# A change to a kernel

A Trainium2 kernel in raw Bass. Each change is traced through the code before it is run; then its result is given, and at the end why.

## The inputs

From the reference program:

~~~python
D_MODEL = 1024
BATCH = 1
SEQ = 1024
DEPTH = 1
DEC_BATCH = 8
DEC_SEQ = 16
PAST_LEN = 256
CHUNK = 64
HEAD_DIM = 64
ATTN_SCALE = HEAD_DIM ** -0.5
NEG_INF = -1e30
EPS = 1e-6
A_HEADS = 8
A_WIDTH = A_HEADS * HEAD_DIM
A_BACK_CHUNKS = 8
A_PAST = A_BACK_CHUNKS * CHUNK
A_BAND = (A_BACK_CHUNKS + 1) * CHUNK
REL_CLIP = 256
REL_SIZE = (CHUNK - 1) + REL_CLIP + 1
B_HEADS = 8
B_KV_HEADS = 2
B_GROUP = B_HEADS // B_KV_HEADS
B_WIDTH = B_HEADS * HEAD_DIM
B_KV_WIDTH = B_KV_HEADS * HEAD_DIM
B_WINDOW = 128
B_BACK_CHUNKS = B_WINDOW // CHUNK
B_PAST = B_BACK_CHUNKS * CHUNK
B_BAND = (B_BACK_CHUNKS + 1) * CHUNK
MIX_WIDTH = A_WIDTH + B_WIDTH
IN_WIDTH = 3 * A_WIDTH + B_WIDTH + 2 * B_KV_WIDTH
PEER_HEADS = 8
N_KEYS = 128
N_EXPERTS = N_KEYS * N_KEYS
PEER_TOPK = 16
D_KEY = 256
D_HALF = D_KEY // 2
PEER_BLOCK = 128
kernel_name = "hymba_chunk_band_swa_peer_stream_step"
_drawn_inputs = setup_inputs
def setup_inputs(seed: int = 0) -> dict:
    key = jax.random.key(seed)
    ks = jax.random.split(key, 20)
    f32 = jnp.float32
    la = min(A_PAST, PAST_LEN)
    lb = min(B_WINDOW, PAST_LEN)
    def nrm(k, shape, scale):
        return jax.random.normal(k, shape, f32) * scale
    return {
        "x_prompt": nrm(ks[0], (BATCH, SEQ, D_MODEL), 1.0),
        "x_sample": nrm(ks[1], (DEC_BATCH, DEC_SEQ, D_MODEL), 1.0),
        "cache_a_k": nrm(ks[2], (DEPTH, DEC_BATCH, la, A_HEADS, HEAD_DIM), 1.0),
        "cache_a_v": nrm(ks[3], (DEPTH, DEC_BATCH, la, A_HEADS, HEAD_DIM), 1.0),
        "cache_b_k": nrm(ks[4], (DEPTH, DEC_BATCH, lb, B_KV_HEADS, HEAD_DIM), 1.0),
        "cache_b_v": nrm(ks[5], (DEPTH, DEC_BATCH, lb, B_KV_HEADS, HEAD_DIM), 1.0),
        "norm1_g": 1.0 + nrm(ks[6], (DEPTH, D_MODEL), 0.02),
        "w_in": nrm(ks[7], (DEPTH, D_MODEL, IN_WIDTH), D_MODEL ** -0.5),
        "rel_bias": nrm(ks[8], (DEPTH, A_HEADS, REL_SIZE), 0.1),
        "sinks": nrm(ks[9], (DEPTH, B_HEADS), 0.5),
        "out_norm_a_g": 1.0 + nrm(ks[10], (DEPTH, A_WIDTH), 0.02),
        "out_norm_b_g": 1.0 + nrm(ks[11], (DEPTH, B_WIDTH), 0.02),
        "w_out": nrm(ks[12], (DEPTH, MIX_WIDTH, D_MODEL), MIX_WIDTH ** -0.5),
        "norm2_g": 1.0 + nrm(ks[13], (DEPTH, D_MODEL), 0.02),
        "w_query": nrm(ks[14], (DEPTH, D_MODEL, PEER_HEADS * D_KEY), D_MODEL ** -0.5),
        "sub_keys": nrm(ks[15], (DEPTH, PEER_HEADS, 2, N_KEYS, D_HALF), D_HALF ** -0.5),
        "expert_u": nrm(ks[16], (DEPTH, N_EXPERTS, D_MODEL), D_MODEL ** -0.5),
        "expert_v": nrm(ks[17], (DEPTH, N_EXPERTS, D_MODEL), PEER_HEADS ** -0.5),
        "norm_f_g": 1.0 + nrm(ks[18], (D_MODEL,), 0.02),
    }
def setup_inputs(seed=0):
    import zlib
    import numpy as np
    out = dict(_drawn_inputs(seed))
    spreads = {}
    factors = {'out_norm_a_g': 9.629, 'out_norm_b_g': 9.61, 'norm2_g': 8.95, 'norm_f_g': 8.414}
    for name, (base, spread) in spreads.items():
        noise = np.random.default_rng([zlib.crc32(name.encode()), seed]).standard_normal(out[name].shape)
        drawn = base * np.exp(spread * noise) if base else spread * noise
        out[name] = __import__('jax').numpy.asarray(drawn.astype(out[name].dtype))
    for name, factor in factors.items():
        out[name] = (out[name] * factor).astype(out[name].dtype)
    return out
~~~

## The kernel

This version passes the check below. Parts that the changes do not touch are left out, as marked.

~~~python
import concourse.bass as bass
from concourse import mybir
from concourse.alu_op_type import AluOpType as ALU
from contextlib import ExitStack
F32 = mybir.dt.float32
U32 = mybir.dt.uint32
BF16 = mybir.dt.bfloat16
ACT = mybir.ActivationFunctionType
AX_X = mybir.AxisListType.X
P = 128
D = 1024
KD = D // P
HD = 64
H = 8
AW = H * HD
NT_PROMPT = 8
NT = 9
W_IN = 3 * AW + AW + 4 * HD
A_BLK = 5
A_KEYS = A_BLK * P
B_KEYS = 2 * P
STREAMS = 8
FR = 16
# ... lines 24 to 54 left out
select_length = sum(STEP_LENGTH[s[0]] for s in SELECTION)
before = 0
# ... lines 57 to 65 left out
for s in SELECTION:
    slot = 0
    while spent >= sum(FIRST_SHARE[:slot + 1]) and slot < 7:
        slot += 1
    FIRST_AT.setdefault(slot, []).append(s)
    spent += STEP_LENGTH[s[0]]
ARENA = 56000
# ... lines 73 to 80 stand in the diff
S_KEYS = S_B.stop
class Chain:
    def __init__(self, eng, sem):
        self.eng, self.sem, self.n = eng, sem, 0
# ... lines 85 to 91 left out
    def pass_on(self):
        self.eng.sem_inc(self.sem, 1)
# ... lines 94 to 97 left out
def invert_rms(dve, ch, r, squares, tmp, width):
    v, q = tmp[:, 0, :], tmp[:, 1, :]
    ch.mark(dve.tensor_scalar(v, squares, 1.0 / width, EPS, ALU.mult, ALU.add))
    ch.mark(dve.reciprocal(r, r))
    ch.settle()
    ch.mark(dve.tensor_tensor(q, r, r, ALU.mult))
    ch.settle()
    ch.mark(dve.tensor_tensor(q, q, v, ALU.mult))
    ch.settle()
    ch.mark(dve.tensor_scalar(q, q, -0.5, 1.5, ALU.mult, ALU.add))
    ch.settle()
# ... lines 109 to 115 stand in the diff
    ctx = ExitStack()
    with ctx:
        def sem(name):
            return ctx.enter_context(nc.semaphore(name))
        PS = ctx.enter_context(nc.psum_tensor("PS", [P, 8, 512], F32))
# ... lines 121 to 137 left out
        w_in_sb = carve(KD, W_IN)
        w_query_sb = arena_t[:, 0:KD * 2048].rearrange("p (a b) -> p a b", a=KD)
        subk_sb = arena_t[:, KD * 2048:KD * 2048 + 16 * P].rearrange("p (a b) -> p a b", a=16)
        shared_top = top[0]
        RING_AT = shared_top
        w_out_sb = carve(KD, D)
# ... lines 144 to 165 left out
        oT = carve(KD, P)
        qT = carve(KD * P + FR)
# ... lines 168 to 170 left out
        g1_sb = carve(KD)
        g_ab_sb = carve(KD)
# ... lines 173 to 175 left out
        rstd = carve(3)
# ... lines 177 to 184 left out
        v_0, vb_0, vb_1 = carve(AW), carve(P), carve(P)
        top[0] += 3
        ROWS_AT = top[0]
        x_sb = [carve(D), carve(D), x_2]
        z = carve(Z_IN)
        xT = carve(KD, P)
        sc = [carve(A_KEYS) for _ in range(4)]
        xn = carve(KD, P)
        v_ring = [v_0] + [carve(AW) for _ in range(V_RING - 1)]
        vb_ring = [vb_0, vb_1, carve(P)]
        xn_flat = xn.rearrange("p a b -> p (a b)")
        PT, OA, OB, OB_SAMPLE, SSQ, UNIT = 4, 6, 2, 7, 5, 7
        Q_FIRST, K_FIRST = 2, 3
        const_in = sem("const_in")
        g1_in = sem("g1_in")
        w_in_in = [sem(f"w_in_in{c}") for c in range(5)]
        w_out_in = sem("w_out_in")
        x_in = [sem(f"x_in{p}") for p in range(3)]
        masks = sem("masks")
        pool_chain = sem("pool_chain")
# ... lines 205 to 212 stand in the diff
        kv_stored = sem("kv_stored")
        qkT_psum = sem("qkT_psum")
        qT_ready = sem("qT_ready")
# ... lines 216 to 311 left out
        ACC, Q_BANK, K_BANK = 0, 6, 7
# ... lines 313 to 348 left out
        def xb(n):
            b = 2 + 2 * (n % 2)
            return PS[:, b:b + 2, :].rearrange("p a b -> p (a b)")
# ... lines 352 to 363 stand in the diff
                sp.dma_start(sink_sb[:, 0:H], sinks[0:1, :].broadcast_to([P, H])).then_inc(const_in, 16)
                sp.dma_start(sink_sb[:, H:H + 2], sink_rows).then_inc(const_in, 16)
                sp.dma_start(bias_a_sb, bias_a).then_inc(const_in, 16)
                sp.dma_start(bias_b_sb, bias_b).then_inc(const_in, 16)
                sp.dma_start(w_out_sb, w_out.rearrange("(k p) n -> p k n", p=P)).then_inc(w_out_in, 16)
                def store_kv(t):
                    sp.wait_ge(z_ready, 5 * t + 5)
                    sample = t == NT_PROMPT
                    rows = slice(0, P) if sample else slice((t - 4) * P, (t - 3) * P)
                    sp.dma_start((ak_s if sample else ak_p)[rows, :], z[:, AW:2 * AW]).then_inc(kv_stored, 16)
                    sp.dma_start((av_s if sample else av_p)[rows, :], v_ring[t % V_RING]).then_inc(kv_stored, 16)
                    if t >= NT_PROMPT - 1:
                        sp.dma_start(bk_s if sample else bk_p, z[:, 3 * AW:Z_IN]).then_inc(kv_stored, 16)
                        sp.dma_start(bv_s if sample else bv_p, vb_ring[t % VB_RING]).then_inc(kv_stored, 16)
                def store_h(t):
                    sp.wait_ge(h_ready, 4 * t + 4)
                    sp.dma_start(h_dram[t * P:(t + 1) * P, :], x_sb[t % 3]).then_inc(h_stored, 16)
                    sp.wait_ge(h_stored, 16 * t + 16)
                def load_keys(b):
                    q = cache_k_in[b % 2]
                    sp.dma_start(ckT_sb[b % 2].rearrange("p a b -> p (a b)"), ckT[b * P:(b + 1) * P, :]).then_inc(q, 16)
                    sp.dma_start(ckbT_sb[b % 2], ckbT[b * P:(b + 1) * P, :]).then_inc(q, 16)
                def load_values(b):
                    q, fr = cache_v_in[b % 2], slice(b * FR, (b + 1) * FR)
                    sp.dma_start(cv_sb[b % 2], cv[b * CA:(b + 1) * CA, :].rearrange("(a p) c -> p a c", p=P)).then_inc(q, 16)
                    sp.dma_start(cvb_sb[b % 2], cvb[b * P:(b + 1) * P, :]).then_inc(q, 16)
# ... lines 390 to 402 left out
                for t in range(NT_PROMPT):
                    if t >= 4:
                        store_kv(t)
                    if t >= 1:
                        store_h(t - 1)
# ... lines 408 to 413 stand in the diff
                sp.dma_start(bias_s_sb, bias_s).then_inc(bias_s_in, 16)
                load_keys(0)
# ... lines 416 to 419 left out
                sp.wait_ge(qkT_psum, 4 * NT)
                sp.dma_start(g2_bc, g2[0:1, :].broadcast_to([P, D])).then_inc(g2_in, 16)
# ... lines 422 to 431 left out
                sp.dma_start(gf_bc, gf[0:1, :].broadcast_to([P, D])).then_inc(gf_in, 16)
                for t in range(NT):
                    if t + 1 < NT:
                        spread(t + 1)
                    if t >= 1:
                        store(t - 1)
                        if t + 2 < NT:
# ... lines 439 to 441 left out
                store(NT - 1)
                sp.wait_ge(y_stored, 16 * NT)
            @block.gpsimd
            def _(pool):
# ... lines 446 to 448 left out
                pool.memset(eps, EPS).then_inc(ident_ready, 1)
                pool.wait_ge(ident_ready, 1)
# ... lines 451 to 456 stand in the diff
                pool.wait_ge(masks, 2)
                pool.wait_ge(const_in, 16 * 5)
                pool.memset(bias_a_sb[0:64, :, A_KEYS - 64:A_KEYS], NEG).then_inc(masks, 1)
# ... lines 460 to 465 stand in the diff
                pool.dma_start(subk_sb.rearrange("p a b -> p (a b)"), subk).then_inc(w_query_ready, 16)
                pool.wait_ge(kv_stored, 16 * 14)
# ... lines 468 to 476 left out
                for c in range(3):
                    if c:
                        pool.wait_ge(pick_ready, c)
                    rows = slice(32 * c, 32 * c + 32)
                    pool.affine_select(out=pick[rows, :], in_=pick[rows, :], compare_op=ALU.not_equal, fill=1.0,
                                       base=0, pattern=[[-1, 32]], channel_multiplier=1).then_inc(pick_ready, 1)
                pool.wait_ge(pick_ready, 3)
                for t in range(NT):
                    pool.wait_ge(routed, t + 1)
                    for o in range(SLOTS):
# ... lines 487 to 489 left out
                        if n == 0:
                            pool.wait_ge(do_psum, STREAMS)
                            pool.wait_ge(ssq_psum, NT)
                        if n == RING - FIRST_BLOCK:
                            pool.wait_ge(wo_psum, 4 * NT)
# ... lines 495 to 501 left out
            def _(act):
                def norm(t):
# ... lines 504 to 531 stand in the diff
                        act.mul(qT[:, 4 * P * half:4 * P * (half + 1)], PS[:, bank, :], SCALE).then_inc(qT_ready, 1)
                def exps(t, m):
                    w = width(t, m)
# ... lines 535 to 542 left out
                def evacuate(t, m):
                    w = min(width(t, m), 4 * P)
                    for h in range(2):
                        act.wait_ge(pT_psum, 16 * t + 2 * m + h + 1)
                        act.wait_ge(o_psum, 8 * t + m)
                        act.copy(pT[:, h, 0:w // P, :].rearrange("p a b -> p (a b)"), PS[:, PT + h, 0:w]).then_inc(pT_ready, 1)
                def evacuate_own(t, m):
                    act.wait_ge(own_psum, owns(8 * t + m))
                    act.copy(pT[:, :, A_BLK - 1, :], PS[:, PT, 0:2 * P].rearrange("p (a b) -> p a b", a=2))\
                       .then_inc(own_ready, 1)
# ... lines 553 to 559 stand in the diff
                        act.wait_ge(wo_psum, 4 * t)
                    half = slice(4 * g, 4 * g + 4)
                    act.copy(oT[:, half, :].rearrange("p a b -> p (a b)"), PS[:, bank, :]).then_inc(oT_ready, 1)
                    act.wait_ge(oT_ready, 2 * t + g + 1)
                    squares_of = xn if t < NT_PROMPT else sq_s
                    act.activation(squares_of[:, half, :], oT[:, half, :], ACT.Square).then_inc(sq_ready, 1)
                def out_rms(t):
                    act.wait_ge(sso_ready, t + 1)
                    act.activation(rstd[:, 1:3], ss[:, 1:3], ACT.Sqrt, bias=eps, scale=1.0 / AW).then_inc(rmso_ready, 1)
                def stream(b):
                    for r in range(2):
                        s = sc_s[2 * (b % 2) + r]
                        for g, cols in enumerate((S_A, S_B)):
                            c = 4 * (b % 2) + 2 * g + r
                            act.wait_ge(dnm_ready, b + 1)
                            act.activation(s[:, cols], s[:, cols], ACT.Exp, bias=nm[:, c:c + 1],
# ... lines 576 to 579 left out
                def stream_turned(b):
                    for r in range(2):
# ... lines 582 to 584 left out
                        act.copy(pT[:, r, 0:3, :].rearrange("p a b -> p (a b)"), PS[:, PT + r, 0:3 * P]).then_inc(dpT_ready, 1)
                        act.copy(pT[0:48, r, 3, :], PS[0:48, PT + r, 3 * P:4 * P]).then_inc(dpT_ready, 1)
                def route(t, step, k=0):
                    p = t % 2
                    queries_in, keys_in = (Q_FIRST, K_FIRST) if t == 0 else (Q_BANK, K_BANK)
                    if step == "norm":
                        act.wait_ge(h_in[t % 3], 16 * (t // 3) + 16)
                        if t == 0:
                            act.wait_ge(kv_stored, 16 * 14)
                            act.wait_ge(qkT_psum, 4 * NT)
# ... lines 595 to 604 left out
                    if step == "q":
                        act.wait_ge(q_psum, 4 * t + k + 1)
                        act.copy(qT2.rearrange("p a b -> p (a b)"), PS[:, queries_in, :]).then_inc(q_ready, 1)
                    if step == "keys":
# ... lines 609 to 613 left out
                        at = 4 * (k % 2)
                        act.copy(s_sb[:, at:at + 4, :].rearrange("p a b -> p (a b)"), PS[:, keys_in, :])\
# ... lines 616 to 619 left out
                    if step == "turned":
                        act.wait_ge(turn_psum, 2 * t + 2)
                        act.copy(gate_T[p], PS[:, keys_in, 0:P]).then_inc(gate_T_ready, 1)
                        act.wait_ge(gate_T_ready, t + 1)
                def squares(t):
                    act.wait_ge(acc_free, t + 1)
                    act.wait_ge(split_ready, 3 * min(t + 3, NT))
                    act.wait_ge(x2T_psum, min(t + 3, NT))
                    act.activation(x2, hb[t % 3], ACT.Square, accum_out=ss2[:, 1:2]).then_inc(ssf_ready, 1)
                    act.wait_ge(ssf_ready, t + 1)
                    act.activation(rstd2[:, 1:2], ss2[:, 1:2], ACT.Sqrt, bias=eps, scale=1.0 / D)\
# ... lines 631 to 633 left out
                for k in PIECES:
                    piece(0, k)
                queries(0)
                norm(1)
                for t in range(NT_PROMPT):
                    exps(t, 0)
                    for m in range(8):
                        if m < 7:
# ... lines 642 to 650 stand in the diff
                    queries(t + 1)
                    out_rms(t)
                    if t + 2 < NT:
# ... lines 654 to 672 left out
                for t in range(NT):
                    for f in range(FOURS):
                        if t + 1 < NT:
# ... lines 676 to 685 left out
                        for g in range(4):
                            tok = 32 * g + f
                            act.activation(wz[n % 2][:, g, 31:32], a_gelu[n % 2][:, g:g + 1], ACT.Copy,
                                           scale=gate_T[t % 2][:, tok:tok + 1]).then_inc(wgt_ready, 1)
                squares(NT - 1)
            @block.vector
            def _(dve):
# ... lines 693 to 706 stand in the diff
                    dve.wait_ge(qkT_psum, 4 * t + 2)
                    dve.tensor_copy(k_to, PS[:, 1, :].rearrange("p (a b) -> p a b", a=4)).then_inc(kT_ready, 1)
                    dve.wait_ge(qkT_psum, 4 * t + 4)
                    dve.tensor_copy(kb_all[:, slot] if t < NT_PROMPT else kb_new, PS[:, SSQ, 0:P]).then_inc(kT_ready, 1)
                def out_rms(t):
# ... lines 712 to 714 left out
                    invert_rms(dve, ch, rstd[:, 1:3], ss[:, 1:3], newton, AW)
                def residual(t, i):
                    group, half, bank = out_place(t, i)
                    cols = slice(512 * half, 512 * half + 512)
# ... lines 719 to 721 left out
                    dve.scalar_tensor_tensor(out=x_sb[t % 3][:, cols], in0=PS[:, bank, :], scalar=rstd[:, 1 + group:2 + group],
                                             in1=x_sb[t % 3][:, cols], op0=ALU.mult, op1=ALU.add).then_inc(h_ready, 1)
# ... lines 724 to 746 left out
                def normalise(t, m):
# ... lines 748 to 755 left out
                    for h in range(2):
                        s = sc[2 * (m % 2) + h][:, 0:w]
                        dve.tensor_scalar(s, s, rcp[:, 2 * m + h:2 * m + h + 1], None, ALU.mult).then_inc(p_ready, 1)
# ... lines 759 to 774 left out
                def stream_normalise(b):
# ... lines 776 to 783 left out
                    for r in range(2):
                        for g, cols in enumerate((S_A, S_B)):
                            s, c = sc_s[2 * q + r][:, cols], 4 * q + 2 * g + r
                            dve.tensor_scalar(s, s, rcp[:, c:c + 1], None, ALU.mult).then_inc(dp_ready, 1)
# ... lines 788 to 805 left out
                def route(t, step, k=0, h=0):
                    p = t % 2
                    hs = slice(QSP * k, QSP * (k + 1))
                    if step == "norm":
# ... lines 810 to 814 left out
                        dve.scalar_tensor_tensor(out=x2, in0=hb[t % 3], scalar=rstd2[:, 0:1], in1=g2_bc,
                                                 op0=ALU.mult, op1=ALU.mult).then_inc(x2_ready, 1)
# ... lines 817 to 826 left out
                    if step == "halves":
# ... lines 828 to 833 left out
                        if h == 3:
                            dve.sem_inc(halves_done, 1)
                    if step == "sums":
# ... lines 837 to 844 left out
                        at = 0
# ... lines 846 to 864 left out
                    if step == "experts":
# ... lines 866 to 868 left out
                        ch.mark(dve.tensor_tensor(onehot, rank.unsqueeze(1).broadcast_to([P, TOPK, CAND]),
                                                  fi[:, l, :].unsqueeze(2).broadcast_to([P, TOPK, CAND]), ALU.is_equal))
                        ch.settle()
                        ch.mark(dve.tensor_tensor(onehot, onehot,
                                                  expert_of[:, l, :].unsqueeze(1).broadcast_to([P, TOPK, CAND]), ALU.mult))
# ... lines 874 to 877 left out
                    if step == "shift":
                        dve.tensor_tensor(gate.rearrange("p (h k) -> p h k", h=H), fv,
                                          fv[:, :, 0:1].broadcast_to([P, H, TOPK]), ALU.subtract).then_inc(g_shift, 1)
                    if step == "gates":
# ... lines 882 to 887 left out
                        dve.tensor_tensor(g3, g3, gden.unsqueeze(2).broadcast_to([P, H, TOPK]), ALU.mult)\
# ... lines 889 to 897 left out
                def finish(t):
                    dve.wait_ge(rmsf_ready, t + 1)
                    if t == 0:
                        dve.wait_ge(gf_in, 16)
                    invert_rms(dve, ch, rstd2[:, 1:2], ss2[:, 1:2], newton2, D)
# ... lines 903 to 912 stand in the diff
                dve.wait_ge(masks, 4)
                for t in range(NT_PROMPT):
                    if t:
# ... lines 916 to 918 left out
                        residual(t - 1, 3)
                    for m in range(8):
# ... lines 921 to 928 stand in the diff
                                dve.tensor_scalar(w_out_sb[:, k, :], w_out_sb[:, k, :], g_ab_sb[:, k:k + 1], None, ALU.mult)\
                                   .then_inc(gw_ready, 1)
# ... lines 931 to 934 left out
                    if t + 2 < NT:
# ... lines 936 to 961 left out
                for t in range(NT):
                    for f in range(FOURS):
                        n = t * FOURS + f
                        steps = DVE_AT.get(f, ()) if t + 1 < NT else ()
# ... lines 966 to 973 left out
                collect(NT - 1)
                finish(NT - 1)
            @block.tensor
# ... lines 977 to 1006 stand in the diff
                        pe.wait_ge(s_read, 16 * t)
                        pe.wait_ge(pT_ready, 16 * t)
                    for bank, z0 in ((0, 0), (1, AW), (PT, 2 * AW)):
                        for k in range(4):
                            mm = tr(bank, k, z[:, z0 + k * P:z0 + (k + 1) * P])
                        mm.then_inc(qkT_psum, 1)
                    if t:
                        out_squares(t - 1)
                    tr(SSQ, 0, z[:, 3 * AW:Z_IN]).then_inc(qkT_psum, 1)
                def out_squares(t):
                    for g in range(2):
                        pe.wait_ge(sq_ready, 2 * t + g + 1)
                        for k in range(4):
                            squares_of = xn if t < NT_PROMPT else sq_s
                            mm = pe.matmul(PS[:, SSQ, 2 * P + g:2 * P + g + 1], squares_of[:, 4 * g + k, :], ones,
                                           start=(k == 0), stop=(k == 3))
                    mm.then_inc(ssq_psum, 1)
                def scores(t, m):
# ... lines 1025 to 1033 left out
                    for at in range(0, w, 4 * P):
                        n = min(w - at, 4 * P)
                        for h in range(2):
                            rows = slice(64 * h, 64 * h + 64)
                            keys = k_all[rows, m, k0 + at:k0 + at + n] if m < 4 else kb_all[rows, k0:k0 + n]
                            bank = 2 * h + at // (4 * P) if m < 4 else h
                            mm = pe.matmul(PS[:, bank, 0:n], qT[rows, m * P:(m + 1) * P], keys, start=True, stop=True)
                    mm.then_inc(s_psum, 1)
                def turn(t, m):
# ... lines 1043 to 1047 left out
                    for h in range(2):
# ... lines 1049 to 1051 left out
                        for k in range(min(width(t, m) // P, 4)):
                            mm = tr(PT + h, k, sc[2 * (m % 2) + h][:, k * P:(k + 1) * P])
                        mm.then_inc(pT_psum, 1)
                def turn_own(t, m):
                    pe.wait_ge(pT_ready, 2 * (8 * t + m) + 1)
                    for h in range(2):
                        mm = tr(PT, h, sc[2 * (m % 2) + h][:, 4 * P:A_KEYS])
                    mm.then_inc(own_psum, 1)
                def weigh(t, m):
# ... lines 1061 to 1064 left out
                    if m == 0:
                        pe.wait_ge(z_ready, 5 * t + 5)
                        if t:
                            pe.wait_ge(h_ready, 4 * t - 1)
                    for k in range(n):
                        for h in range(2):
# ... lines 1071 to 1076 left out
                            mm = pe.matmul(out, v, pT[:, h, k, :], start=(k == 0), stop=(k == n - 1))
                    mm.then_inc(o_psum, 1)
                def out_project(t, i):
                    group, half, bank = out_place(t, i)
                    pe.wait_ge(oT_ready, 2 * t + 2)
                    if t == 0:
                        pe.wait_ge(gw_ready, KD)
                    if bank == UNIT and t < NT_PROMPT:
                        pe.wait_ge(z_ready, 5 * t + 10)
                    for k in range(4 * group, 4 * group + 4):
                        mm = pe.matmul(PS[:, bank, :], oT[:, k, :], w_out_sb[:, k, 512 * half:512 * half + 512],
                                       start=(k % 4 == 0), stop=(k % 4 == 3))
                    mm.then_inc(wo_psum, 1)
                def stream_scores(b):
# ... lines 1091 to 1100 left out
                    for c0, n, rhs, chunk in ((0, CA, lambda rows, j: ckT_sb[p][rows, j, :], 0),
# ... lines 1102 to 1104 left out
                        for j in range(4):
                            for r in range(2):
                                rows, q0 = slice(64 * r, 64 * r + 64), (chunk + j) * P + b * FR
                                mm = pe.matmul(PS[32 * j:32 * j + 32, r, c0:c0 + n], qT[rows, q0:q0 + 2 * FR],
                                               rhs(rows, j), start=True, stop=True)
                    mm.then_inc(ds_psum, 1)
# ... lines 1111 to 1121 left out
                def stream_values(b):
# ... lines 1123 to 1127 left out
                    for j in range(4):
                        at = slice(j * P + b * FR, j * P + b * FR + FR)
# ... lines 1130 to 1135 left out
                    for i in range(2):
                        for r in range(2):
# ... lines 1138 to 1142 left out
                            mm = pe.matmul(out, v, w, start=(i == 0), stop=(i == 1))
                    mm.then_inc(do_psum, 1)
                def spread_x(n):
# ... lines 1146 to 1148 left out
                    if n == 0:
                        pe.wait_ge(routed, 1)
                        pe.wait_ge(gate_T_ready, 1)
                        pe.wait_ge(sso_ready, NT)
# ... lines 1153 to 1157 left out
                    for c in range(2):
                        mm = pe.matmul(PS[:, 2 + 2 * (n % 2) + c, :], pick[0:96, j:j + 1].broadcast_to([96, P]),
                                       x3[t % 2][0:96, g, 512 * c:512 * c + 512], start=True, stop=True)
                    mm.then_inc(xb_ready, 1)
                def weigh_experts(n, c):
                    t, f = n // FOURS, n % FOURS
                    if c == 0:
# ... lines 1165 to 1167 left out
                        if n == 0:
                            pe.wait_ge(h_ready, 4 * NT)
                    for g in range(4):
                        r = (4 * n + g) % RING
                        mm = pe.matmul(PS[32 * g:32 * g + 32, ACC + c, :], wz[n % 2][:, g, 31 - f:63 - f],
                                       uv[r][:, D + 512 * c:D + 512 * c + 512], start=(f == 0), stop=(f == FOURS - 1))
                    if c == 1:
                        mm.then_inc(four_used, 1)
                def route(t, step, k=0, l=0):
                    queries_in, keys_in = (Q_FIRST, K_FIRST) if t == 0 else (Q_BANK, K_BANK)
                    if step == "x2T":
# ... lines 1179 to 1184 left out
                        for j in range(KD):
                            mm = pe.transpose(PS[:, queries_in + j // 4, (j % 4) * P:(j % 4 + 1) * P],
                                              x2[:, j * P:(j + 1) * P], ident)
                        mm.then_inc(x2T_psum, 1)
                    if step == "q":
                        if t == 0 and l == 0 and k == 0:
                            pe.wait_ge(w_query_ready, 16 * (KD + 1))
# ... lines 1192 to 1196 left out
                        for j in range(KD):
                            mm = pe.matmul(PS[:, queries_in, l * P:(l + 1) * P], w_query_sb[:, j, c:c + P], x2T[:, j, :],
                                           start=(j == 0), stop=(j == KD - 1))
                        if l == 3:
                            mm.then_inc(q_psum, 1)
                    if step == "keys":
# ... lines 1203 to 1205 left out
                        for l in range(4):
                            mm = pe.matmul(PS[:, keys_in, l * P:(l + 1) * P], qT2[:, l, :], subk_sb[:, 4 * k + l, :],
                                           start=True, stop=True)
                        mm.then_inc(key_psum, 1)
                    if step == "turn":
                        pe.wait_ge(eidx_ready, H * t + H)
                        pe.transpose(PS[:, queries_in, 0:P], eidx, ident).then_inc(turn_psum, 1)
                        pe.wait_ge(gate_ready, t + 1)
# ... lines 1214 to 1231 stand in the diff
                    pe.wait_ge(masks, 4)
                    turn_qk(t + 1)
                    for i in range(3):
# ... lines 1235 to 1261 left out
                for t in range(NT):
# ... lines 1263 to 1273 left out
def kernel(x_prompt, x_sample, cache_a_k, cache_a_v, cache_b_k, cache_b_v, norm1_g, w_in, rel_bias, sinks,
           out_norm_a_g, out_norm_b_g, w_out, norm2_g, w_query, sub_keys, expert_u, expert_v, norm_f_g):
    import numpy as np
# ... lines 1277 to 1279 left out
    def turned_b(a):
        return a.reshape(2, 4, 64, *a.shape[1:]).swapaxes(0, 1).reshape(a.shape)
    rel = np.asarray(rel_bias)[0]
    dist = 512 + np.arange(128)[:, None] - np.arange(640)[None, :]
    bias_a = rel[:, np.clip(dist, -63, 256) + 63].transpose(1, 0, 2)
    slope = 2.0 ** -np.arange(1, 9, dtype=np.float32)
    q, c = np.arange(128)[:, None], np.arange(256)[None, :]
    outside = (c // 64 < q // 64) | (c // 64 > q // 64 + 2)
    bias_b = np.where(outside[:, None, :], np.float32(-1e30),
                      -slope[None, :, None] * np.abs(128 + q - c).astype(np.float32)[:, None, :]).astype(np.float32)
    frame = np.arange(16)[:, None]
    rel_s = rel[:, np.clip(256 + frame - np.arange(272)[None, :], -63, 256) + 63]
    alibi_s = -slope[:, None, None] * np.abs(128 + frame - np.arange(144)[None, :]).astype(np.float32)[None]
    bias_s = np.zeros((4, 32, 2, 432), np.float32)
    sink_rows = np.zeros((4, 32, 2), np.float32)
    for j in range(4):
        for r in range(2):
            bias_s[j, :16, r, 0:272] = rel_s[2 * j + r]
            bias_s[j, :16, r, 288:304] = alibi_s[4 * r + j][:, 128:144]
            bias_s[j, :16, r, 304:432] = alibi_s[4 * r + j][:, 0:128]
            sink_rows[j, :16, r] = np.asarray(sinks)[0, 4 * r + j]
    w = np.asarray(w_in)[0]
    qb = w[:, 1536:2048].reshape(1024, 2, 4, 64).transpose(0, 2, 1, 3).reshape(1024, 512)
    w = np.concatenate([w[:, :1536], qb, w[:, 2048:]], axis=1)
    ck = np.asarray(cache_a_k)[0].transpose(0, 2, 3, 1).reshape(8, 4, 128, 256).transpose(0, 2, 1, 3)
# ... lines 1305 to 1310 stand in the diff
        "cvb": np.asarray(cache_b_v)[0].reshape(8 * 128, 128),
        "g1": np.asarray(norm1_g)[0].reshape(8, 128).T,
        "w_in": w,
        "bias_a": bias_a, "bias_b": bias_b, "bias_s": bias_s.reshape(128, 2, 432),
        "sinks": np.asarray(sinks).reshape(2, 4).T.reshape(1, 8),
        "sink_rows": sink_rows.reshape(128, 2),
        "g_ab": np.concatenate([np.asarray(out_norm_a_g)[0], turned_b(np.asarray(out_norm_b_g)[0])]).reshape(8, 128).T,
        "w_out": np.concatenate([np.asarray(w_out)[0, :512], turned_b(np.asarray(w_out)[0, 512:])]),
        "g2": np.asarray(norm2_g),
        "w_query": np.asarray(w_query)[0],
        "subk": np.asarray(sub_keys)[0].transpose(3, 0, 1, 2).reshape(128, 2048),
        "experts": np.concatenate([np.asarray(expert_u)[0], np.asarray(expert_v)[0]], axis=1),
        "gf": np.asarray(norm_f_g).reshape(1, 1024),
# ... lines 1324 to 1326 left out
    for name, a in arrays.items():
        a = np.ascontiguousarray(a)
# ... lines 1329 to 1337 left out
    return tuple(np.asarray(r[f"out_{i}"]).reshape(s) for i, s in enumerate(final))
~~~

## The check

Each version is built for the chip and then run in the instruction-level simulator with its race detector on. The run must end, and the outputs must be finite and agree with the reference within bounds. A version can fail by a data race, a semaphore race, a deadlock, NaN or inf, wrong values, a read of memory that it has not written, or a refusal by the build. The simulator fills memory that was never written with NaN and refuses most reads of bytes that still belong to an earlier tile.

## Change 1, to the kernel above

~~~diff
--- before.py
+++ after.py
@@ -73,8 +73,15 @@
 V_RING, VB_RING = 6, 3
 Z_IN = 3 * AW + P
 BLOCKS = (0, 1, 3, 4, 2)
-PIECES = range(7)
-PIECE_AT = {m: m for m in PIECES}
+PIECES = range(5)
+FILL = ((2, 4), (2, 4), (4, 2), (2, 4), (2, 2), (2, 2), (2, 2), (2, 2))
+FILL_SAMPLE = ((2, 6), (2, 6), (2, 6), (2, 6), (2, 6), (0, 0), (0, 0), (0, 0))
+def fill(t, m, behind):
+    counts = FILL if t + 1 < NT_PROMPT else FILL_SAMPLE
+    first = sum(sum(c) for c in counts[:m]) + (counts[m][0] if behind else 0)
+    return [(i // KD, i % KD) for i in range(first, first + counts[m][behind])]
+def ends(t, m, behind):
+    return [k for k, j in fill(t, m, behind) if j == KD - 1]
 OUT_ORDER = ((1, 0, 2), (1, 1, 3), (0, 0, 6), (0, 1, 7))
 OUT_ORDER_SAMPLE = ((1, 0, 0), (1, 1, 1), (0, 0, 6), (0, 1, 7))
 S_A, S_B = slice(0, CA + FR), slice(CA + 2 * FR, CA + 3 * FR + CB)
@@ -109,7 +116,7 @@
     ch.mark(dve.tensor_tensor(r, r, q, ALU.mult))
     ch.settle()
 def build(nc, ins, outs):
-    (x_prompt, x_sample, ckT, cv, ckbT, cvb, g1, w_in, bias_a, bias_b, bias_s, sinks, sink_rows,
+    (x_prompt, x_sample, xT_in, ckT, cv, ckbT, cvb, g1, w_in, bias_a, bias_b, bias_s, sinks, sink_rows,
      g_ab, w_out, g2, w_query, subk, experts, gf) = ins
     (y_p, y_s, ak_p, av_p, bk_p, bv_p, ak_s, av_s, bk_s, bv_s) = outs
     h_dram = nc.dram_tensor("h_scratch", (NT * P, D), F32, kind="Internal").ap()
@@ -205,8 +212,8 @@
         dve_chain = sem("dve_chain")
         ss_ready = sem("ss_ready")
         rms_ready = sem("rms_ready")
-        xn_ready = sem("xn_ready")
-        xT_psum = sem("xT_psum")
+        rstd_ready = sem("rstd_ready")
+        xT_loaded = sem("xT_loaded")
         xT_ready = sem("xT_ready")
         proj_psum = sem("proj_psum")
         z_ready = sem("z_ready")
@@ -352,12 +359,21 @@
         with nc.Block() as block:
             @block.sync
             def _(sp):
-                sp.dma_start(x_sb[0], x_prompt[0:P, :]).then_inc(x_in[0], 16)
+                def load_turned(t):
+                    if t:
+                        sp.wait_ge(proj_psum, 5 * t)
+                    sp.dma_start(xT.rearrange("p a b -> p (a b)"), xT_in[t * P:(t + 1) * P, :]).then_inc(xT_loaded, 16)
                 w_v = w_in.rearrange("(k p) n -> p k n", p=P)
                 sp.dma_start(g1_sb, g1).then_inc(g1_in, 16)
+                load_turned(0)
                 for c in BLOCKS:
                     cols = slice(512 * c, min(512 * c + 512, W_IN))
-                    sp.dma_start(w_in_sb[:, :, cols], w_v[:, :, cols]).then_inc(w_in_in[c], 16)
+                    for half in range(2):
+                        ks = slice(4 * half, 4 * half + 4)
+                        sp.dma_start(w_in_sb[:, ks, cols], w_v[:, ks, cols]).then_inc(w_in_in[c], 16)
+                    if c == BLOCKS[0]:
+                        sp.dma_start(x_sb[0], x_prompt[0:P, :]).then_inc(x_in[0], 16)
+                load_turned(1)
                 sp.dma_start(x_sb[1], x_prompt[P:2 * P, :]).then_inc(x_in[1], 16)
                 sp.dma_start(x_sb[2], x_prompt[2 * P:3 * P, :]).then_inc(x_in[2], 16)
                 sp.dma_start(g_ab_sb, g_ab).then_inc(const_in, 16)
@@ -408,6 +424,8 @@
                         if t + 2 < NT:
                             rows = x_prompt[(t + 2) * P:(t + 3) * P, :] if t + 2 < NT_PROMPT else x_sample
                             sp.dma_start(x_sb[(t + 2) % 3], rows).then_inc(x_in[(t + 2) % 3], 16)
+                    if t + 2 < NT:
+                        load_turned(t + 2)
                 sp.dma_start(hb[0], h_dram[0:P, :]).then_inc(h_in[0], 16)
                 store_kv(NT_PROMPT)
                 sp.wait_ge(s_read, 16 * NT_PROMPT)
@@ -451,6 +469,12 @@
                 pool.affine_select(out=ident, in_=ident, compare_op=ALU.not_equal, fill=1.0, base=0,
                                    pattern=[[-1, P]], channel_multiplier=1).then_inc(ident_ready, 1)
                 pool.wait_ge(ident_ready, 2)
+                def gain(t):
+                    if t == 0:
+                        pool.wait_ge(g1_in, 16)
+                    pool.wait_ge(xT_loaded, 16 * (t + 1))
+                    pool.tensor_tensor(xT, xT, g1_sb.unsqueeze(2).broadcast_to([P, KD, P]), ALU.mult).then_inc(xT_ready, 1)
+                gain(0)
                 pool.memset(ones, 1.0).then_inc(masks, 1)
                 pool.wait_ge(masks, 1)
                 pool.memset(qT[:, KD * P:KD * P + FR], 0.0).then_inc(masks, 1)
@@ -460,6 +484,8 @@
                 pool.wait_ge(masks, 3)
                 pool.memset(bias_a_sb[64:P, :, 0:64], NEG).then_inc(masks, 1)
                 pool.wait_ge(masks, 4)
+                for t in range(1, NT):
+                    gain(t)
                 pool.wait_ge(proj_psum, 5 * NT)
                 for k in range(KD):
                     pool.dma_start(w_query_sb[:, k, :], w_query[k * P:(k + 1) * P, :]).then_inc(w_query_ready, 16)
@@ -504,28 +530,26 @@
                     act.wait_ge(x_in[t % 3], 16 * (t // 3) + 16)
                     if t >= 2:
                         act.wait_ge(ssq_psum, t - 1)
-                    if t:
-                        act.wait_ge(xT_psum, 2 * t)
                     act.activation(xn_flat, x_sb[t % 3], ACT.Square, accum_out=ss[:, 0:1]).then_inc(ss_ready, 1)
                     act.wait_ge(ss_ready, t + 1)
                     act.activation(rstd[:, 0:1], ss[:, 0:1], ACT.Sqrt, bias=eps, scale=1.0 / D).then_inc(rms_ready, 1)
                 def piece(t, k):
-                    if k < 2:
-                        return
-                    c = BLOCKS[k - 2]
-                    act.wait_ge(proj_psum, 5 * t + k - 1)
+                    c, scale = BLOCKS[k], rstd[:, 0:1]
+                    act.wait_ge(proj_psum, 5 * t + k + 1)
+                    if k == 0:
+                        act.wait_ge(rstd_ready, t + 1)
                     if c == 1 and t >= 5:
                         act.wait_ge(kv_stored, 32 * (t - 4) if t < NT_PROMPT else 16 * 10)
                     if c in (2, 4) and t >= 2:
                         act.wait_ge(o_psum, 8 * (t - 1))
                     if c == 2:
-                        act.copy(v_ring[t % V_RING], PS[:, UNIT, :]).then_inc(z_ready, 1)
+                        act.activation(v_ring[t % V_RING], PS[:, UNIT, :], ACT.Copy, scale=scale).then_inc(z_ready, 1)
                     elif c == 4:
-                        act.copy(vb_ring[t % VB_RING], PS[:, UNIT, P:2 * P])
-                        act.copy(z[:, 3 * AW:Z_IN], PS[:, UNIT, 0:P]).then_inc(z_ready, 1)
+                        act.activation(vb_ring[t % VB_RING], PS[:, UNIT, P:2 * P], ACT.Copy, scale=scale)
+                        act.activation(z[:, 3 * AW:Z_IN], PS[:, UNIT, 0:P], ACT.Copy, scale=scale).then_inc(z_ready, 1)
                     else:
                         at = {0: 0, 1: AW, 3: 2 * AW}[c]
-                        act.copy(z[:, at:at + AW], PS[:, UNIT, :]).then_inc(z_ready, 1)
+                        act.activation(z[:, at:at + AW], PS[:, UNIT, :], ACT.Copy, scale=scale).then_inc(z_ready, 1)
                 def queries(t):
                     for i, (bank, half) in enumerate(((0, 0), (PT, 1))):
                         act.wait_ge(qkT_psum, 4 * t + 2 * i + 1)
@@ -553,7 +577,6 @@
                 def output(t, g, bank):
                     if t < NT_PROMPT:
                         act.wait_ge(o_psum, 8 * t + 4 + 4 * g)
-                        act.wait_ge(xT_psum, 2 * t + 4)
                     else:
                         act.wait_ge(do_psum, STREAMS)
                     if t:
@@ -642,9 +665,11 @@
                             exps(t, m + 1)
                         if m == 4:
                             output(t, 0, OA)
+                        for k in ends(t, m, 0):
+                            piece(t + 1, k)
                         evacuate(t, m)
-                        if m in PIECE_AT:
-                            piece(t + 1, PIECE_AT[m])
+                        for k in ends(t, m, 1):
+                            piece(t + 1, k)
                         if has_own(t, m):
                             evacuate_own(t, m)
                     output(t, 1, OB)
@@ -693,14 +718,10 @@
                 ch = Chain(dve, dve_chain)
                 def norm(t):
                     dve.wait_ge(rms_ready, t + 1)
+                    if t:
+                        dve.wait_ge(z_ready, 5 * t)
                     invert_rms(dve, ch, rstd[:, 0:1], ss[:, 0:1], newton[:, :, 0:1], D)
-                    dve.tensor_scalar(xn_flat, x_sb[t % 3], rstd[:, 0:1], None, ALU.mult).then_inc(xn_ready, 1)
-                def piece(t, k):
-                    if k < 2:
-                        dve.wait_ge(xT_psum, 2 * t + k + 1)
-                        dve.tensor_tensor(xT[:, 4 * k:4 * k + 4, :], PS[:, UNIT, :].rearrange("p (b c) -> p b c", c=P),
-                                          g1_sb[:, 4 * k:4 * k + 4].unsqueeze(2).broadcast_to([P, 4, P]),
-                                          ALU.mult).then_inc(xT_ready, 1)
+                    dve.sem_inc(rstd_ready, 1)
                 def keys(t):
                     slot = slice(t * P, (t + 1) * P)
                     k_to = k_all[:, :, slot] if t < NT_PROMPT else k_new
@@ -903,10 +924,7 @@
                     ch.restart()
                     dve.scalar_tensor_tensor(out=hb[t % 3], in0=hb[t % 3], scalar=rstd2[:, 1:2], in1=gf_bc,
                                              op0=ALU.mult, op1=ALU.mult).then_inc(y_ready, 1)
-                dve.wait_ge(g1_in, 16)
                 norm(0)
-                for k in PIECES:
-                    piece(0, k)
                 keys(0)
                 norm(1)
                 dve.wait_ge(const_in, 16 * 5)
@@ -921,8 +939,6 @@
                         normalise(t, m)
                         if m < 7:
                             reduce(t, m + 1)
-                        if m in PIECE_AT:
-                            piece(t + 1, PIECE_AT[m])
                         if t == 0 and m == 3:
                             dve.wait_ge(w_out_in, 16)
                             for k in range(KD):
@@ -977,30 +993,24 @@
             def _(pe):
                 def tr(bank, k, src):
                     return pe.transpose(PS[:, bank, k * P:(k + 1) * P], src, ident)
-                def piece(t, k):
-                    if k < 2:
-                        if k == 0:
-                            pe.wait_ge(xn_ready, t + 1)
+                def project(t, k, j):
+                    c = BLOCKS[k]
+                    if t == 0:
+                        if j % 4 == 0:
+                            pe.wait_ge(w_in_in[c], 16 * (j // 4 + 1))
+                    if j == 0:
+                        if k:
+                            pe.wait_ge(z_ready, 5 * t + k)
+                        else:
+                            pe.wait_ge(xT_ready, t + 1)
                             if t >= 2:
                                 pe.wait_ge(h_ready, 4 * (t - 1))
-                        else:
-                            pe.wait_ge(xT_ready, 2 * t + 1)
-                        for j in range(4):
-                            mm = tr(UNIT, j, xn[:, 4 * k + j, :])
-                        mm.then_inc(xT_psum, 1)
-                        return
-                    c = BLOCKS[k - 2]
-                    if t == 0:
-                        pe.wait_ge(w_in_in[c], 16)
-                    if k == 2:
-                        pe.wait_ge(xT_ready, 2 * t + 2)
-                    else:
-                        pe.wait_ge(z_ready, 5 * t + k - 2)
+                                pe.wait_ge(z_ready, 5 * t)
                     w = min(512, W_IN - 512 * c)
-                    for j in range(KD):
-                        mm = pe.matmul(PS[:, UNIT, 0:w], xT[:, j, :], w_in_sb[:, j, 512 * c:512 * c + w],
-                                       start=(j == 0), stop=(j == KD - 1))
-                    mm.then_inc(proj_psum, 1)
+                    mm = pe.matmul(PS[:, UNIT, 0:w], xT[:, j, :], w_in_sb[:, j, 512 * c:512 * c + w],
+                                   start=(j == 0), stop=(j == KD - 1))
+                    if j == KD - 1:
+                        mm.then_inc(proj_psum, 1)
                 def turn_qk(t):
                     pe.wait_ge(z_ready, 5 * t + 4)
                     if t:
@@ -1214,18 +1224,21 @@
                         pe.transpose(PS[:, keys_in, 0:P], gate, ident).then_inc(turn_psum, 1)
                 pe.wait_ge(ident_ready, 2)
                 for k in PIECES:
-                    piece(0, k)
+                    for j in range(KD):
+                        project(0, k, j)
                 turn_qk(0)
                 scores(0, 0)
                 for t in range(NT_PROMPT):
                     for m in range(8):
                         if m < 7:
                             scores(t, m + 1)
+                        for k, j in fill(t, m, 0):
+                            project(t + 1, k, j)
                         if m:
                             weigh(t, m - 1)
                         turn(t, m)
-                        if m in PIECE_AT:
-                            piece(t + 1, PIECE_AT[m])
+                        for k, j in fill(t, m, 1):
+                            project(t + 1, k, j)
                         if has_own(t, m):
                             turn_own(t, m)
                     weigh(t, 7)
@@ -1305,6 +1318,8 @@
     arrays = {
         "x_prompt": np.asarray(x_prompt).reshape(1024, 1024),
         "x_sample": np.asarray(x_sample).reshape(128, 1024),
+        "xT": np.concatenate([np.asarray(x_prompt).reshape(1024, 1024), np.asarray(x_sample).reshape(128, 1024)])
+              .reshape(9, 128, 8, 128).transpose(0, 3, 2, 1).reshape(9 * 128, 1024),
         "ckT": ck.reshape(1024, 1024),
         "cv": np.asarray(cache_a_v)[0].reshape(8 * 256, 512),
         "ckbT": np.asarray(cache_b_k)[0].transpose(0, 2, 3, 1).reshape(8 * 128, 128),
~~~

### Trace

1. The hunks, in order.
   - Constants: `PIECES` becomes 5, and `fill` and `ends` spread 40 matmuls per tile over the head slots.
   - `build` takes `xT_in`; semaphores `rstd_ready` and `xT_loaded` replace `xn_ready` and `xT_psum`.
   - SP: `load_turned` fills `xT`. Each `w_in` block is loaded as two DMAs on `w_in_in[c]`. The `x_sb[0]` load moves.
   - Pool: `gain(t)` multiplies `xT` by `g1_sb` in place.
   - ACT: `norm` and `output` lose their `xT_psum` waits. `piece` scales UNIT (bank 7) by `rstd[:, 0:1]`. The calls are re-placed by `ends`.
   - DVE: `norm` gains a `z_ready` wait and a `rstd_ready` increment; `piece` goes.
   - PE: `project(t, k, j)` issues one matmul at a time.
   - Host: adds the `"xT"` array.

2. Host layout. The array reshaped to (9,128,8,128) is [tile, row, k, feature]. `transpose(0, 3, 2, 1)` gives [tile, feature, k, row], so DRAM row `t*128+feature` holds k*128+row. That fills `xT[feature, k, row]`, which is what `xT[:, j, :]` needs as the stationary operand. The dict order x_prompt, x_sample, xT, ckT matches the unpacking. The row scale commutes with the projection, and z has rows on partitions, so `scale=rstd[:, 0:1]` is the right factor.

3. Counts. `FILL` sums to 6+6+6+6+4+4+4+4 = 40, and `FILL_SAMPLE` to 5*8 = 40. Under `FILL` the piece ends (indices 7, 15, 23, 31, 39) fall at m=1 front, m=2 front, m=3 behind, m=5 behind and m=7 behind. The next piece starts at m=1 behind, m=2 behind, m=4 front and m=6 front.

4. Can PE and ACT lock? At m=1 PE issues scores(t,2), 6-7, weigh(t,0), turn(t,1), then index 8, which waits `z_ready` for piece 0. ACT does exps(t,2), then piece 0; scores(t,2) has already been issued. At m=4, index 24 waits for piece 2, which ACT runs at m=3 after `evacuate(t, 3)`; that needs `o_psum` 8t+3, the weigh(t,2) issued at PE's m=3. At m=6, index 32 waits for piece 3 at ACT's m=5. For the sample tile, index 8 at m=1 front waits for piece 0 from m=0 behind. No cycle appears.

5. Does the load chain lock? `load_turned(1)` waits `proj_psum` 5. That needs w_in, `gain(0)`, and ACT pieces through `rstd_ready` 1. `x_sb[0]` is issued after the first block, before this wait. The constants come after it, and Pool's `const_in` 80 wait comes after `gain(0)`. Later `load_turned(t+2)` waits 5(t+2), met by tile t+1 in loop t. For tile 5, `kv_stored` 32 comes from `store_kv(4)`, issued after `load_turned(5)`, which needs only `proj_psum` 25. It advances.

6. Is `xT` itself safe? Each load waits for every projection of the previous tile, which implies the previous gain and load finished. `xT_loaded` therefore never has two DMAs in flight. Pool reads SBUF operands only, after `g1_in`. The last gain is ordered before overlays that wait for `proj_psum` 45 or `z_ready` 45.

7. Do the removed `xT_psum` waits expose `ss`, `rstd` or `xn`? ACT's norm(t+2) follows its own pieces of t+1, whose first waits `rstd_ready`, posted after DVE settled and had read `ss`. `rstd` is overwritten by ACT after its own reads, and DVE waits `z_ready` 5t. For `xn`, norm(t) waits `ssq_psum` t-1, so `output(t-1)` writes after the earlier PE squares read it; the old transposes no longer exist.

8. Bank 7. Pieces k>0 wait `z_ready` 5t+k. Tile t>=2 waits `h_ready` and `z_ready` 5t at k=0. Tile 1 waits only `xT_ready`, but scores(0,·) consumes qT, which ACT writes after its last piece of tile 0; the scores wait itself lies in omitted lines. The open group in bank 7 is interleaved only with scores (0-3), turns (4, 5) and weigh (6, 2), so no other `start` clears its bits.

9. The `w_in` split. SP issues, with nothing between them:
   `for half in range(2): ... sp.dma_start(w_in_sb[:, ks, cols], w_v[:, ks, cols]).then_inc(w_in_in[c], 16)`.
   PE, for t == 0: `if j % 4 == 0: pe.wait_ge(w_in_in[c], 16 * (j // 4 + 1))`.
   At j=0 the threshold is 16; at j=4 it is 32. The total for each c is 32.

10. Can the value 16 come from something other than half 0 landing? Both DMAs are in flight on one semaphore. The Trainium skill's page on DMA states that each DMA's 16 increments come from up to 16 engines finishing independently, and that when two DMAs in flight share a semaphore, a wait for the first's count can pass on the second's early completions. For c=0, eleven increments from half 0 and five from half 1 also make 16, while five engines still owe half 0's bytes. Being issued from the same queue gives no completion order according to that page.

11. Does any line close this? SP has no wait between the halves. PE's other waits before project(0,0,0) are `ident_ready` and `xT_ready` 1, neither of which follows half 0. The j=4 wait for 32 is sound, but matmuls j=0..3 already read `w_in_sb[:, 0:4, ...]`. The same shape holds for all five blocks. The other shared DMA counters visible here, such as `const_in` 16*5 and `w_query_ready` 16*(KD+1), are waited on at the full total, and `store_h` waits for each store before the next.

12. Weighing. Layout, fill counts, slot order and buffer reuse hold on the printed lines. The partial wait of 16 on a semaphore carrying two concurrent DMAs does not, and it is met at the first projection. The matching memory hazard on `w_in_sb` is its consequence; the defect is an ambiguous wait, so the forecast is a semaphore race.

Verdict before the run: it fails with a semaphore race (chance of passing: 7 in 100).

### Result

The version failed with a semaphore race.

~~~text
SemaphoreRace: PE (I-17240) waits for semaphore $104 w_in_in0 >= 16, which can be met by SP (I-54) (incremented it to 16) and also by SP (I-55) (incremented it to 32): on hardware the wait may pass after either.
~~~

## Trying a fix

Steps 9 to 11 found this fault: PE's wait for `w_in_in0` >= 16 can be met by SP's I-54 or I-55, the two halves of block 0. Each half needs its own semaphore; waiting for 32 would give up the early start. All five blocks are mended.

~~~diff
--- before.py
+++ after.py
@@ -205,5 +205,5 @@
         const_in = sem("const_in")
         g1_in = sem("g1_in")
-        w_in_in = [sem(f"w_in_in{c}") for c in range(5)]
+        w_in_in = [sem(f"w_in_in{c}") for c in range(10)]
         w_out_in = sem("w_out_in")
         x_in = [sem(f"x_in{p}") for p in range(3)]
@@ -371,5 +371,5 @@
                     for half in range(2):
                         ks = slice(4 * half, 4 * half + 4)
-                        sp.dma_start(w_in_sb[:, ks, cols], w_v[:, ks, cols]).then_inc(w_in_in[c], 16)
+                        sp.dma_start(w_in_sb[:, ks, cols], w_v[:, ks, cols]).then_inc(w_in_in[c + 5 * half], 16)
                     if c == BLOCKS[0]:
                         sp.dma_start(x_sb[0], x_prompt[0:P, :]).then_inc(x_in[0], 16)
@@ -998,5 +998,5 @@
                     if t == 0:
                         if j % 4 == 0:
-                            pe.wait_ge(w_in_in[c], 16 * (j // 4 + 1))
+                            pe.wait_ge(w_in_in[c + 5 * (j // 4)], 16)
                     if j == 0:
                         if k:
~~~

Each of the ten semaphores now receives 16 from one DMA, so a wait for 16 means that its half has landed, and j=0 and j=4 wait for the matching halves. Five more semaphores are taken; the total rests on left-out lines but is likely within the 256 on the core, of which some are reserved. The first message may have hidden another race, such as tile 1 entering bank 7 without its own `z_ready` wait. The printed order makes a pass likely. Chance of passing: 82 in 100.

The patched version passed the check.

The run confirms that the patch cures the fault: the program now counts each half on its own semaphore and the check passes, though the patched version was not run on a chip. No overlap is given up, and the split loads stay. The forecast's semaphore total was a guess at left-out lines, but the build accepted it. Tile 1 entering bank 7 without its own `z_ready` wait raised no message. A semaphore for each half is one cure and not the only one, as the try has it: SP could instead wait for 16 on `w_in_in[c]` before it issues the second half, which would keep the two loads from overlapping.

## Why change 1 failed

The deciding rule comes from the race detector: when several DMAs share a semaphore, an increment of theirs that a wait does not count must be ordered after the wait, or after the increments that the wait counts. The second half's increments were ordered after neither. Before the change, each `w_in_in[c]` carried a single DMA, so its wait for 16 was a wait for the full total. A chip could be harmed: matmuls j=0 to 3 could read weight rows not yet written (not run). The wait for 32 was sound.

The trace in hindsight. The forecast was right, and steps 9 to 11 decided it.

Step 11 has one false phrase: the other shared counters "are waited on at the full total". `kv_stored` is awaited by ACT at 32, 64, 96 and 160 (`16 * 10`) of a total 224. Those waits hold for another reason: the next `store_kv` needs a `z_ready` value that ACT gives only after the wait. `xT_loaded` likewise is waited at partial values, with `proj_psum` separating its loads.

Step 8 leans on a scores wait in left-out lines. The patched version keeps the fill schedule, the `xT` path and the bank 7 use, so the doubts of steps 2 to 8 are settled as far as the check goes.

To carry over. When several DMAs share a semaphore, as the pieces of a split load do, check every wait below the full total: unless the later DMA's increments are ordered after that wait, or after the increments that it counts, the count does not say which DMA has landed.
